# A change to a kernel

A Trainium2 kernel in Tile for eight cores. Each change is traced through the code before it is run; then its result is given, and at the end why.

## The inputs

From the reference program:

~~~python
D_MODEL = 1024
BATCH = 1
SEQ = 256
DEPTH = 1
CHUNK = 64
Q_BLOCK = 128
EPS = 1e-6
M_HEADS = 4
M_DK = 128
M_DV = 256
M_QK = M_HEADS * M_DK
M_V = M_HEADS * M_DV
CONV_W = 4
D_HEADS = 8
D_DH = 64
D_QK = D_HEADS * 2 * D_DH
D_V = D_HEADS * 2 * D_DH
X_HEADS = 4
X_DH = D_MODEL // X_HEADS
N_MEM = 256
N_EXPERTS = 32
TOP_K = 4
D_FF = D_MODEL
SWIGLU_LIMIT = 7.0
SWIGLU_ALPHA = 1.702
N_BRANCHES = 2
IN_SIZES = [M_QK, M_QK, M_V, M_V, 2 * M_HEADS, D_QK, D_QK, D_V, N_BRANCHES * D_MODEL]
N_IN = sum(IN_SIZES)
IN_SPLITS = np.cumsum(IN_SIZES[:-1]).tolist()
kernel_name = "hybrid_mlstm_diffattn_moe_stream_block"
_drawn_inputs = setup_float32
def setup_float32(seed: int = 0) -> dict:
    key = jax.random.key(0)
    ks = jax.random.split(key, 32)
    f32 = jnp.float32
    D, E, L = D_MODEL, N_EXPERTS, DEPTH
    def nrm(k, shape, scale):
        return jax.random.normal(k, shape, f32) * scale
    def gain(k, shape):
        return 1.0 + nrm(k, shape, 0.02)
    f_bias = jnp.broadcast_to(jnp.linspace(3.0, 6.0, M_HEADS, dtype=f32), (L, M_HEADS))
    b_if = jnp.concatenate([nrm(ks[3], (L, M_HEADS), 0.1), f_bias + nrm(ks[4], (L, M_HEADS), 0.1)], axis=-1)
    return {
        "x": nrm(ks[0], (BATCH, SEQ, D), 1.0),
        "mem": nrm(ks[1], (BATCH, N_MEM, D), 1.0),
        "norm_mix": gain(ks[2], (L, D)),
        "w_in": nrm(ks[5], (L, D, N_IN), D ** -0.5),
        "conv_w": nrm(ks[6], (L, CONV_W, 2 * M_QK), CONV_W ** -0.5),
        "b_if": b_if,
        "mlstm_gain": gain(ks[7], (L, M_HEADS, M_DV)),
        "diff_lambda": nrm(ks[8], (L, 4, D_DH), 0.1),
        "diff_gain": gain(ks[9], (L, 2 * D_DH)),
        "w_branch_m": nrm(ks[10], (L, M_V, D), M_V ** -0.5),
        "w_branch_d": nrm(ks[11], (L, D_V, D), D_V ** -0.5),
        "b_gate": nrm(ks[12], (L, N_BRANCHES * D), 0.1),
        "w_out": nrm(ks[13], (L, D, D), D ** -0.5),
        "norm_xattn": gain(ks[14], (L, D)),
        "norm_mem": gain(ks[15], (L, D)),
        "wq_x": nrm(ks[16], (L, D, D), D ** -0.5),
        "wkv_x": nrm(ks[17], (L, D, 2 * D), D ** -0.5),
        "wo_x": nrm(ks[18], (L, D, D), D ** -0.5),
        "norm_ffn": gain(ks[19], (L, D)),
        "w_router": nrm(ks[20], (L, D, E), D ** -0.5),
        "b_router": nrm(ks[21], (L, E), 0.01),
        "w_gu": nrm(ks[22], (L, E, D, 2 * D_FF), D ** -0.5),
        "b_gu": nrm(ks[23], (L, E, 2 * D_FF), 0.02),
        "w_dn": nrm(ks[24], (L, E, D_FF, D), D_FF ** -0.5),
        "b_dn": nrm(ks[25], (L, E, D), 0.02),
        "norm_final": gain(ks[26], (D,)),
    }
def setup_float32(seed=0):
    import zlib
    import numpy as np
    out = dict(_drawn_inputs(seed))
    spreads = {}
    factors = {'mlstm_gain': 2.921,
     'norm_xattn': 5.213,
     'norm_mem': 4.819,
     'b_router': 16.257,
     'b_gu': 21.649,
     'b_dn': 25.066,
     'norm_final': 7.897,
     'norm_ffn': 5.545}
    for name, (base, spread) in spreads.items():
        noise = np.random.default_rng([zlib.crc32(name.encode()), seed]).standard_normal(out[name].shape)
        drawn = base * np.exp(spread * noise) if base else spread * noise
        out[name] = __import__('jax').numpy.asarray(drawn.astype(out[name].dtype))
    for name, factor in factors.items():
        out[name] = (out[name] * factor).astype(out[name].dtype)
    return out
def setup_inputs():
    return {k: jnp.asarray(v).astype(jnp.bfloat16) for k, v in setup_float32(0).items()}
~~~

## The kernel

This version passes the check below. Parts that the changes do not touch are left out, as marked.

~~~python
import concourse.bass as bass
from concourse import mybir
AF = mybir.ActivationFunctionType
ALU = mybir.AluOpType
AX = mybir.AxisListType
F32 = mybir.dt.float32
BF = mybir.dt.bfloat16
HF = mybir.dt.float16
G = [list(range(8))]
EPS = 1e-6
CAP = 64
NEG = -1.0e30
MIDSZ = 56
EXPSZ = 138
AHEAD = 4
EARLYSZ = 74
GRP = ((0, 512), (512, 256), (768, 256))
def input_shard_spec():
    A = ("core_a", "core_b", "hbm")
    return {
        "w_gu": (None, A, None, None),
        "b_gu": (None, A, None),
# ... lines 23 to 31 left out
def kernel(tc, ins, outs):
    nc = tc.nc
    V, S, PE, GP = nc.vector, nc.scalar, nc.tensor, nc.gpsimd
    out = outs[0]
    def gather_all(dst, src, repeat=None, rearrange=None):
        kw = {"repeat": repeat} if repeat else {"rearrange": rearrange}
        if repeat == PMAJ:
            kw["sizes"] = {"k": 8}
        elif repeat == CMAJ:
            kw["sizes"] = {"c": 4}
        with tc.collective(replica_groups=G, shared_outs=[dst], sems=1) as cc:
            (recv,) = cc.sems
            inc = cc.remote_dma_broadcast_einops(dst, src, remote_sem=recv, **kw)
            cc.wait_inc(recv, inc, acquire=[dst])
    KMAJ = "R p f -> S p R f"
    CMAJ = "R (c r) f -> S r R c f"
    PMAJ = "R (q k) f -> S (R q) k f"
    with tc.sbuf_pool(name="const", bufs=1) as cp, tc.sbuf_pool(name="arena", bufs=1) as ar:
        def place(base, limit):
            pos = [base]
            def alloc(shape, dt, name):
                n = 1
                for s in shape[1:]:
                    n *= s
                n = (n * (4 if dt == F32 else 2) + 31) // 32 * 32
                t = ar.tile(shape, dt, name=name, offset=pos[0])
                pos[0] += n
                assert pos[0] <= limit, (name, pos[0], limit)
                return t
            return alloc, pos
        MID = MIDSZ * 1024
        TOP = MID + EXPSZ * 1024
        md, md_pos = place(0, MID)
# ... lines 65 to 70 left out
        rowsA = cp.tile([8, 128], BF, name="rowsA")
        nc.scalar.dma_start(out=rowsA[:], in_=ins["norm_mix"][0].rearrange("(k p) -> k p", p=128))
        bif8 = cp.tile([128, 8], BF, name="bif8")
        nc.scalar.dma_start(out=bif8[:], in_=ins["b_if"][0].partition_broadcast(128))
        nc.scalar.dma_start(out=wif8[:], in_=w_in[:, 3072:3080].rearrange("(k p) c -> p k c", p=128))
        mhalf = cp.tile([128, 2], F32, name="mhalf")
        GP.memset(mhalf[:], -0.5)
        warm = cp.tile([128, 2], F32, name="warm")
# ... lines 79 to 86 left out
        def load_in(dst, off, n):
            nc.sync.dma_start(out=dst, in_=w_in[:, bass.ds(off, n)].rearrange("(k p) c -> p k c", p=128))
# ... lines 89 to 93 left out
        rowsB = cp.tile([20, 128], BF, name="rowsB")
        rowsD = cp.tile([8, 128], BF, name="rowsD")
        small = []
        def bcast(name, dram_row, n):
            t = cp.tile([128, n], BF, name=name)
            small.append((t[:], dram_row.partition_broadcast(128)))
            return t
        def one_small():
            if small:
                d, a = small.pop(0)
                nc.sync.dma_start(out=d, in_=a)
        for g in range(2):
            small.append((rowsD[4 * g : 4 * g + 4, :], ins["conv_w"][0][:, bass.ds(h2 * 128 + g * 512, 128)]))
        rowsG = cp.tile([1, 512], BF, name="rowsG")
# ... lines 108 to 115 left out
        wr = cp.tile([128, 32], BF, name="wr")
        small.append((wr[:], ins["w_router"][0]))
        brb = bcast("brb", ins["b_router"][0], 32)
        rowsC = cp.tile([64, 128], BF, name="rowsC")
        small.append((rowsC[:], ins["b_gu"][0].rearrange("e (k p) -> (e k) p", p=128)))
        bdn = cp.tile([4, 1024], BF, name="bdn")
        small.append((bdn[:], ins["b_dn"][0]))
        rowsF = cp.tile([4, 256], BF, name="rowsF")
# ... lines 124 to 145 left out
        def load_w(name, dram, n, pm=True):
            t = md([128, 8, n], BF, name)
            nc.sync.dma_start(out=t[:], in_=dram.rearrange("(p k) c -> p k c" if pm else "(k p) c -> p k c", p=128))
            one_small()
            return t
# ... lines 151 to 172 left out
        def send(dst, src):
            if len(sent) % 2 == 0:
                one_small()
            d = nc.sync.dma_start(out=dst, in_=src)
            if len(sent) >= AHEAD:
                tc.add_manual_dep(d.ins, sent[-AHEAD].ins.name, mybir.DependencyInfo(mybir.DependencyClass.Sync, mybir.DependencyReason.DATA), reason="bounded DMA queue")
            sent.append(d)
        def stream(n):
            while ring and n:
                e, kind, k, o, _ = ring.pop(0)
                n -= 1
                if kind == 0:
                    t = ar.tile([128, 2048], BF, name=f"gu{e}_{k}", offset=MID + o)
# ... lines 186 to 188 left out
                elif e == 3:
# ... lines 190 to 192 left out
                    t = ar.tile([128, a, n], BF, name=f"dn{e}_{k}", offset=MID + o)
                    send(t[:], ins["w_dn"][0, e, r0 : r0 + 128 * a, c0 : c0 + n].rearrange("(a p) n -> p a n", p=128))
                    dn_t[e][k] = t
                else:
                    t = ar.tile([128, 1024], BF, name=f"dn{e}_{k}", offset=MID + o)
# ... lines 198 to 200 left out
        sc = cp
        ident = cp.tile([128, 128], BF, name="ident")
        GP.memset(ident[:], 1.0)
        GP.affine_select(out=ident[:], in_=ident[:], compare_op=ALU.is_equal, fill=0.0, base=0, pattern=[[-1, 128]], channel_multiplier=1)
        ident32 = er([128, 128], F32, "ident32")
        GP.tensor_copy(ident32[:], ident[:])
        ones_f = cp.tile([128, 128], F32, name="ones_f")
        GP.memset(ones_f[:], 1.0)
        tri1 = er([128, 128], F32, "tri1")
        GP.affine_select(out=tri1[:], in_=ones_f[:], compare_op=ALU.is_ge, fill=0.0, base=0, pattern=[[1, 128]], channel_multiplier=-1)
        ones_b = cp.tile([128, 128], BF, name="ones_b")
        GP.memset(ones_b[:], 1.0)
# ... lines 213 to 217 left out
        GP.memset(tri[:], 0.0)
        GP.affine_select(out=tri[:], in_=tri[:], compare_op=ALU.is_ge, fill=NEG, base=0, pattern=[[1, 128]], channel_multiplier=-1)
        def rsqrt(dst, src, n):
            V.tensor_scalar(out=dst, in0=src, scalar1=n * EPS, scalar2=None, op0=ALU.add)
            e = mhalf[0 : dst.shape[0], 0 : dst.shape[1]]
            GP.tensor_tensor(out=dst, in0=dst, in1=e, op=ALU.pow)
        def sig1(out_, t, num):
            V.scalar_tensor_tensor(out=out_, in0=t, scalar=1.0, in1=num, op0=ALU.add, op1=ALU.mult)
        with tc.psum_pool(name="ps1", bufs=1) as pp:
            def psum(shape, dt=F32, tag="p", bufs=2):
                return pp.tile(shape, dt, name=tag, tag=tag, bufs=bufs)
            def cols(rows, n, name):
                p = psum([128, n], BF, "tp", 1)
                PE.transpose(p[:], rows[:], ident[0:n, 0:n])
                t = cp.tile([128, n], F32, name=name)
                V.tensor_copy(t[:], p[:])
                return t
            junk = er([128, 1024], BF, "junk")
            junk2 = er([128, 1024], BF, "junk2")
            def norm_stats(src, nm):
                ss = sc.tile([128, 2], F32, name=nm + "_ss")
                V.scalar_tensor_tensor(out=junk2[:], in0=src[:, 0, :], scalar=1.0, in1=src[:, 0, :], op0=ALU.mult, op1=ALU.mult, accum_out=ss[:, 0:1])
                S.activation(junk[:], src[:, 1, :], AF.Square, accum_out=ss[:, 1:2])
                return ss
            def norm_rs(ss, nm):
                rs = sc.tile([128, 2], F32, name=nm + "_rs")
                rsqrt(rs[:], ss[:], 1024)
                return rs
            def norm_diag(rs, nm):
                dg = er([128, 2, 128], HF, nm + "_dg")
                for j in range(2):
                    V.tensor_scalar(out=dg[:, j, :], in0=identh[:], scalar1=rs[:, j : j + 1], scalar2=32.0, op0=ALU.mult, op1=ALU.mult)
                return dg
            def norm_T(src, dg, nm):
                T = er([128, 8, 256], HF, nm + "_T")
                pts = []
                for k2 in range(4):
                    pt = psum([128, 2, 256], F32, *(("nt", 2), ("att0", 1), ("nt", 2), ("att1", 1))[k2])
                    for kk in range(2):
                        k = 2 * k2 + kk
                        for j in range(2):
                            PE.matmul(pt[:, kk, j * 128 : (j + 1) * 128], lhsT=src[:, j, k * 128 : (k + 1) * 128], rhs=dg[:, j, :], start=True, stop=True)
                    pts.append(pt)
                return T, pts
            def norm_T_out(T, pts, gain, which):
                for k2 in which:
                    pt = pts[k2]
                    if k2 % 2 == 0:
                        V.tensor_tensor(out=T[:, 2 * k2 : 2 * k2 + 2, :], in0=pt[:], in1=gain[:, 2 * k2 : 2 * k2 + 2].unsqueeze(2).to_broadcast([128, 2, 256]), op=ALU.mult)
                    else:
                        for kk in range(2):
                            k = 2 * k2 + kk
                            S.activation(T[:, k, :], pt[:, kk, :], AF.Copy, scale=gain[:, k : k + 1])
            def proj_T(w, src_T, tag="pj"):
                p = psum([128, 256], F32, tag)
                for k in range(8):
                    PE.matmul(p[:], lhsT=w[:, k, :], rhs=src_T[:, k, :], start=(k == 0), stop=(k == 7))
                return p
            wrm = er([128, 512], BF, "wrm")
            V.memset(wrm[:], 0.0)
            def keep_warm(n, tag="tp", bufs=1):
                p = psum([128, 512], F32, tag, bufs)
                for _ in range(n):
                    PE.matmul(p[:], lhsT=wrm[:, 0:128], rhs=wrm[:], start=True, stop=True)
            stage1 = tc.manual_schedule(engines={mybir.EngineType.PE, mybir.EngineType.Activation, mybir.EngineType.DVE})
            stage1.__enter__()
            identh = cp.tile([128, 128], HF, name="identh")
# ... lines 285 to 292 left out
            bif32 = sc.tile([128, 2], F32, name="bif32")
# ... lines 294 to 303 left out
            gif = sc.tile([128, 2, 2], F32, name="gif")
            V.tensor_tensor(out=gif[:], in0=pif[:], in1=bif32[:].unsqueeze(1).to_broadcast([128, 2, 2]), op=ALU.add)
            fa = sc.tile([128, 2], F32, name="fa")
            V.scalar_tensor_tensor(out=fa[:], in0=gif[:, :, 1], scalar=-1.0, in1=gif[:, :, 1], op0=ALU.mult, op1=ALU.max)
            S.activation(fa[:], fa[:], AF.Exp, scale=-1.0)
            S.activation(fa[:], fa[:], AF.Ln, bias=1.0)
            lf = sc.tile([128, 2], F32, name="lf")
# ... lines 311 to 323 left out
            p = proj_T(wqk[0], hT)
            S.copy(zqk[:, 0, 3:259], p[:])
            pB = psum([128, 2], F32, "sc", 1)
            PE.matmul(pB[:], lhsT=tri1[:], rhs=lf[:], start=True, stop=False)
            PE.matmul(pB[:, 1:2], lhsT=ones_f[:], rhs=lf[:, 0:1], start=False, stop=True)
            Bcol = sc.tile([128, 2], F32, name="Bcol")
            acol = sc.tile([128, 2], F32, name="acol")
            V.tensor_tensor(out=acol[:], in0=gif[:, :, 0], in1=pB[:], op=ALU.subtract)
            V.tensor_copy(Bcol[:], pB[:])
            p = proj_T(wqk[1], hT)
            S.copy(zqk[:, 1, 3:259], p[:])
            par = psum([1, 256], F32, "tp", 1)
            for j in range(2):
# ... lines 337 to 339 left out
            def scores(j):
# ... lines 341 to 346 left out
                mx = sc.tile([128, 2], F32, name=f"dmx{j}")
                for c in range(2):
                    V.memset(ps_[c][0:64, kv - 64 : kv], NEG)
                    V.tensor_reduce(out=mx[:, c : c + 1], in_=ps_[c][:, 0:kv], axis=AX.X, op=ALU.max)
                V.tensor_scalar(out=mx[:], in0=mx[:], scalar1=-0.125, scalar2=None, op0=ALU.mult)
                return ps_, mx
            def expo(j, ps_, mx):
                kv = 128 * (j + 1)
                ee = er([128, 2, 256], HF, f"dee{j}")
                sm = sc.tile([128, 2], F32, name=f"dsm{j}")
                for c in range(2):
                    S.activation(ee[:, c, 0:kv], ps_[c][:, 0:kv], AF.Exp, bias=mx[:, c : c + 1], scale=0.125, accum_out=sm[:, c : c + 1])
                return ee, sm
# ... lines 360 to 372 left out
            ecol = sc.tile([128, 2], F32, name="ecol")
            V.tensor_tensor(out=ecol[:], in0=Bcol[:], in1=pm[:, 256:258], op=ALU.add)
            arg = er([128, 2, 128], F32, "darg")
            V.tensor_tensor(out=arg[:], in0=pm[:, 0:256].rearrange("p (a b) -> p a b", a=2), in1=tri[:].unsqueeze(1).to_broadcast([128, 2, 128]), op=ALU.add)
            sc0 = scores(0)
            Dm = er([128, 3, 128], F32, "Dm")
# ... lines 379 to 398 left out
            gains = sc.tile([128, 512], BF, name="gains")
            S.copy(gains[:], pgn[:])
            dl, mgain, dgain = gains[:, 0:256], gains[:, 256:384], gains[:, 384:512]
            mgh = sc.tile([128, 128], F32, name="mgh")
            GP.tensor_scalar(out=mgh[:], in0=mgain, scalar1=0.5, scalar2=None, op0=ALU.mult)
            lp = sc.tile([128, 2, 64], F32, name="lp")
            dl4 = dl.rearrange("p (a b c) -> p a b c", a=2, b=2)
            GP.tensor_tensor(out=lp[:], in0=dl4[:, :, 0, :], in1=dl4[:, :, 1, :], op=ALU.mult)
            dg8 = sc.tile([128, 128], F32, name="dg8")
# ... lines 408 to 420 left out
            ls = sc.tile([128, 2], F32, name="ls")
            V.tensor_reduce(out=ls[:], in_=lp[:], axis=AX.X, op=ALU.add)
            S.activation(ls[:], ls[:], AF.Exp)
            Pm = er([128, 384], HF, "Pm")
            V.scalar_tensor_tensor(out=Pm[:], in0=pst[:], scalar=0.25 * 128 ** -0.5, in1=Dm[:].rearrange("p a b -> p (a b)"), op0=ALU.mult, op1=ALU.mult)
            S.copy(vd[:, 0, :], pvs[0][:, 256:384])
            S.copy(vd[:, 1, :], pvs[1][:, 256:384])
            S.copy(vext[:, 1, 0:256], pvs[1][:, 0:256])
            for j in range(2):
                S.activation(go[:, j, :], pvs[j][:, 384:512], AF.Tanh, scale=0.5)
                GP.tensor_tensor(out=go[:, j, :], in0=go[:, j, :], in1=mgh[:], op=ALU.mult)
                GP.tensor_tensor(out=go[:, j, :], in0=go[:, j, :], in1=mgh[:], op=ALU.add)
            nlam = sc.tile([128, 1], F32, name="nlam")
            V.tensor_scalar(out=nlam[:], in0=ls[:, 1:2], scalar1=ls[:, 0:1], scalar2=-0.2, op0=ALU.subtract, op1=ALU.add)
            paT = psum([128, 3, 128], HF, "tp", 1)
            aT = er([128, 3, 128], HF, "aT")
            for j in (1, 0):
# ... lines 438 to 443 left out
                aa = er([128, 256], HF, f"daa{j}")
                V.scalar_tensor_tensor(out=aa[:, 0:kv], in0=ee[:, 0, 0:kv], scalar=sm[:, 0:1], in1=t1[:, 0:kv], op0=ALU.mult, op1=ALU.add)
                for kk in range(j + 1):
                    b = 0 if j == 0 else 1 + kk
                    PE.transpose(paT[:, b, :], aa[:, kk * 128 : (kk + 1) * 128], identh[:])
            S.copy(aT[:], paT[:])
            mdg = norm_diag(norm_rs(ss_m, "m"), "m")
            hm = er([128, 2, 128], HF, "hm")
            hd = er([128, 2, 128], HF, "hd")
            junkm = er([128, 256], HF, "junkm")
            rd = sc.tile([128, 2, 4], F32, name="rd")
            s2 = sc.tile([128, 2, 2], F32, name="s2")
# ... lines 456 to 471 left out
            for j in range(2):
                S.activation(junkm[:], pns[j][:, 0:256], AF.Square, scale=rd[:, j, 0:1], accum_out=rd[:, j, 1:2])
            rsqrt(rd[:, :, 2], rd[:, :, 1], 256)
            for j in range(2):
                S.activation(junkm[:, 0:128], po[:, j, :], AF.Square, accum_out=s2[:, j, 0:1])
            rsqrt(s2[:, :, 1], s2[:, :, 0], 128)
            colB = cols(rowsB, 20, "colB")
            mT, mps = norm_T(mt, mdg, "m")
# ... lines 480 to 486 left out
            for j in range(2):
                V.scalar_tensor_tensor(out=hd[:, j, :], in0=po[:, j, :], scalar=s2[:, j, 1:2], in1=dg8[:], op0=ALU.mult, op1=ALU.mult)
                PE.transpose(ptd[:, j, :], hd[:, j, :], identh[:])
            mine1 = md([128, 512], HF, "mine1")
            S.copy(mine1[:, 0:256], pth[:].rearrange("p a b -> p (a b)"))
            V.tensor_copy(mine1[:, 256:512], ptd[:].rearrange("p a b -> p (a b)"))
            ag1_off = md_pos[0]
            ag1 = md([128, 8, 512], HF, "ag1")
            m2, _ = place(ag1_off, md_pos[0])
            xo = er([128, 2, 128], BF, "xo")
            V.tensor_copy(xo[:], xt[:, :, bass.ds(pid_v * 128, 128)])
            gather_all(ag1[:], mine1[:], repeat=PMAJ)
            norm_T_out(mT, mps, colB[:, 4:12], (0, 2))
            hbg = sc.tile([128, 2], F32, name="hbg")
            V.tensor_scalar(out=hbg[:], in0=colB[:, 0:2], scalar1=0.5, scalar2=None, op0=ALU.mult)
            tg = md([128, 2, 256], F32, "tg")
            for g in range(2):
                p = proj_T(wgt[g], hT)
                S.activation(tg[:, g, :], p[:], AF.Tanh, bias=hbg[:, g : g + 1], scale=0.5)
            pxo = psum([128, 2, 128], BF, "tp", 1)
            for j in range(2):
                PE.transpose(pxo[:, j, :], xo[:, j, :], ident[:])
            xTo = md([128, 256], F32, "xTo")
            V.tensor_copy(xTo[:], pxo[:].rearrange("p a b -> p (a b)"))
            pbm = psum([128, 256], F32, "pj")
# ... lines 512 to 514 left out
            for r in range(8):
                PE.matmul(pbd[:], lhsT=wbd[:, r, :], rhs=ag1[:, r, 256:512], start=(r == 0), stop=(r == 7))
            u1 = md([128, 256], F32, "u1")
            u2 = md([128, 256], F32, "u2")
            sig1(u1[:], tg[:, 0, :], pbm[:])
            sig1(u2[:], tg[:, 1, :], pbd[:])
            mine2 = md([128, 256], HF, "mine2")
            V.tensor_add(mine2[:], u1[:], u2[:])
            ag2 = md([128, 8, 256], HF, "ag2")
            gather_all(ag2[:], mine2[:], repeat=PMAJ)
            kx = md([128, 2, 256], HF, "kx")
            for d in range(2):
                p = psum([128, 256], F32, "pj")
                for k in range(8):
                    PE.matmul(p[:], lhsT=wkx[:, k, d * 128 : (d + 1) * 128], rhs=mT[:, k, :], start=(k == 0), stop=(k == 7))
                S.copy(kx[:, d, :], p[:])
            keep_warm(4)
            p = psum([128, 256], F32, "pj")
            for r in range(8):
                PE.matmul(p[:], lhsT=wou[:, r, :], rhs=ag2[:, r, :], start=(r == 0), stop=(r == 7))
            x1 = md([128, 256], F32, "x1")
            V.scalar_tensor_tensor(out=x1[:], in0=p[:], scalar=0.5, in1=xTo[:], op0=ALU.mult, op1=ALU.add)
            mine3 = md([128, 256], HF, "mine3")
            ag3 = md([128, 8, 256], HF, "ag3")
            ss3 = sc.tile([1, 256], F32, name="ss3")
            ag3s = sc.tile([8, 256], F32, name="ag3s")
            sq1 = md([128, 256], BF, "sq1")
            with tc.collective(replica_groups=G, shared_outs=[ag3[:], ag3s[:]], sems=2) as cc:
                V.tensor_scalar(out=mine3[:], in0=x1[:], scalar1=colB[:, 3:4], scalar2=None, op0=ALU.mult)
                inc0 = cc.remote_dma_broadcast_einops(ag3[:], mine3[:], remote_sem=cc.sems[0], repeat=KMAJ)
                S.activation(sq1[:], x1[:], AF.Square)
                pss = psum([1, 256], F32, "sc", 1)
                PE.matmul(pss[:], lhsT=ones_b[:, 0:1], rhs=sq1[:], start=True, stop=True)
                V.tensor_copy(ss3[:], pss[:])
                inc1 = cc.remote_dma_broadcast_einops(ag3s[:], ss3[:], remote_sem=cc.sems[1], repeat="R p f -> S (R p) f")
                cc.wait_inc(cc.sems[0], inc0, acquire=[ag3[:]])
                cc.wait_inc(cc.sems[1], inc1, acquire=[ag3s[:]])
            vx = md([128, 2, 128], HF, "vx")
            for j in range(2):
                p = psum([128, 128], F32, "pj")
# ... lines 555 to 557 left out
            gfo = sc.tile([128, 1], F32, name="gfo")
            V.tensor_scalar(out=gfo[:], in0=colB[:, 2:3], scalar1=32.0, scalar2=None, op0=ALU.mult)
            wrg = sc.tile([128, 32], F32, name="wrg")
# ... lines 561 to 564 left out
            rx = sc.tile([128, 2], F32, name="rx")
            prx = psum([128, 2], F32, "sc", 1)
            qx = m2([128, 2, 256], HF, "qx")
            for d in range(2):
                p = psum([128, 256], F32, "pj")
                for r in range(8):
                    PE.matmul(p[:], lhsT=wqx[:, r, d * 128 : (d + 1) * 128], rhs=ag3[:, r, 0:256], start=(r == 0), stop=(r == 7))
                if d == 0:
                    for j in range(2):
                        PE.matmul(prx[:, j : j + 1], lhsT=ag3s[:, j * 128 : (j + 1) * 128], rhs=ones_f[0:8, 0:1], start=True, stop=True)
                    rsqrt(rx[:], prx[:], 1024)
                    V.tensor_scalar(out=rx[:], in0=rx[:], scalar1=2.0, scalar2=None, op0=ALU.mult)
                if d == 0:
                    S.copy(qx[:, d, :], p[:])
                else:
                    V.tensor_copy(qx[:, d, :], p[:])
            psx = [psum([128, 256], F32, f"att{j}", 1) for j in range(2)]
            for j in range(2):
                for d in range(2):
                    PE.matmul(psx[j][:], lhsT=qx[:, d, j * 128 : (j + 1) * 128], rhs=kx[:, d, :], start=(d == 0), stop=(d == 1))
            xmx = sc.tile([128, 2], F32, name="xmx")
            px = m2([128, 2, 256], HF, "px")
            xsm = sc.tile([128, 2], F32, name="xsm")
            for j in range(2):
                V.tensor_reduce(out=xmx[:, j : j + 1], in_=psx[j][:], axis=AX.X, op=ALU.max)
                V.scalar_tensor_tensor(out=xmx[:, j : j + 1], in0=xmx[:, j : j + 1], scalar=-1.0, in1=rx[:, j : j + 1], op0=ALU.mult, op1=ALU.mult)
                S.activation(px[:, j, :], psx[j][:], AF.Exp, bias=xmx[:, j : j + 1], scale=rx[:, j : j + 1], accum_out=xsm[:, j : j + 1])
            V.reciprocal(xsm[:], xsm[:])
            ptx = psum([128, 2, 256], HF, "tp", 1)
            for j in range(2):
                V.tensor_scalar(out=px[:, j, :], in0=px[:, j, :], scalar1=xsm[:, j : j + 1], scalar2=None, op0=ALU.mult)
                for m in range(2):
                    PE.transpose(ptx[:, m, j * 128 : (j + 1) * 128], px[:, j, m * 128 : (m + 1) * 128], identh[:])
            pTx = m2([128, 2, 256], HF, "pTx")
            V.tensor_copy(pTx[:, 0], ptx[:, 0])
            S.copy(pTx[:, 1], ptx[:, 1])
            p = psum([128, 256], F32, "pj")
            for m in range(2):
                PE.matmul(p[:], lhsT=vx[:, m, :], rhs=pTx[:, m, :], start=(m == 0), stop=(m == 1))
            mine4 = md([128, 256], HF, "mine4")
            V.tensor_copy(mine4[:], p[:])
            ag4 = m2([128, 8, 256], HF, "ag4")
            gather_all(ag4[:], mine4[:], repeat=PMAJ)
            keep_warm(7)
            p = psum([128, 256], F32, "pj")
            for r in range(8):
                PE.matmul(p[:], lhsT=wox[:, r, :], rhs=ag4[:, r, :], start=(r == 0), stop=(r == 7))
            x2 = md([128, 256], F32, "x2")
            V.tensor_add(x2[:], p[:], x1[:])
            x2b = md([128, 256], HF, "x2b")
            sq2 = md([128, 256], BF, "sq2")
            mine5 = md([128, 256], HF, "mine5")
            mine5l = md([128, 2, 33], F32, "mine5l")
            ag5l = md([128, 8, 66], F32, "ag5l")
            ag5 = md([128, 8, 256], HF, "ag5")
            S.activation(sq2[:], x2[:], AF.Square)
            V.tensor_copy(x2b[:], x2[:])
            pr = psum([128, 2, 33], F32, "sc", 1)
            pt5 = psum([128, 2, 128], HF, "att0", 1)
            for j in range(2):
                PE.matmul(pr[:, j, 0:32], lhsT=x2[:, j * 128 : (j + 1) * 128], rhs=wrg[:], start=True, stop=True)
            for j in range(2):
                PE.matmul(pr[:, j, 32:33], lhsT=sq2[:, j * 128 : (j + 1) * 128], rhs=ones_b[:, 0:1], start=True, stop=True)
            for j in range(2):
                PE.transpose(pt5[:, j, :], x2b[:, j * 128 : (j + 1) * 128], identh[:])
            with tc.collective(replica_groups=G, shared_outs=[ag5l[:], ag5[:]], sems=2) as cc:
                V.tensor_copy(mine5l[:], pr[:])
                inc0 = cc.remote_dma_broadcast_einops(ag5l[:], mine5l[:].rearrange("p a b -> p (a b)"), remote_sem=cc.sems[0], repeat=KMAJ)
                S.copy(mine5[:], pt5[:].rearrange("p a b -> p (a b)"))
                inc1 = cc.remote_dma_broadcast_einops(ag5[:], mine5[:], remote_sem=cc.sems[1], repeat=KMAJ)
                cc.wait_inc(cc.sems[0], inc0, acquire=[ag5l[:]])
                rs2 = sc.tile([128, 2], F32, name="rs2")
                agl = ag5l[:].rearrange("p r (j n) -> p j n r", j=2)
                V.tensor_reduce(out=rs2[:].unsqueeze(2), in_=agl[:, :, 32:33, :], axis=AX.X, op=ALU.add)
                rsqrt(rs2[:], rs2[:], 1024)
                cc.wait_inc(cc.sems[1], inc1, acquire=[ag5[:]])
            keep_warm(24)
            stage1.__exit__(None, None, None)
            ustr = cp.tile([128, 128], BF, name="ustr")
            GP.affine_select(out=ustr[:], in_=ones_b[:], compare_op=ALU.is_gt, fill=0.0, base=0, pattern=[[1, 128]], channel_multiplier=-1)
            iota = cp.tile([128, CAP], F32, name="iota")
            GP.iota(iota[:], pattern=[[1, CAP]], base=-256, channel_multiplier=0, allow_small_or_imprecise_dtypes=True)
            rsel = cp.tile([128, 2, 32], BF, name="rsel")
            rtmp = cp.tile([128, 128], mybir.dt.int32, name="rtmp")
            GP.iota(rtmp[:], pattern=[[-1, 128]], base=128, channel_multiplier=1)
            GP.memset(rsel[:], 0.0)
            rt2 = cp.tile([128, 128], mybir.dt.int32, name="rt2")
            V.tensor_scalar(out=rt2[:, 0:16], in0=rtmp[:, 0:16], scalar1=15, scalar2=None, op0=ALU.bitwise_and)
            for j in range(2):
                V.tensor_scalar(out=rsel[:, j, 16 * j : 16 * j + 16], in0=rt2[:, 0:16], scalar1=0.0, scalar2=None, op0=ALU.is_equal)
            V.tensor_scalar(out=rt2[:], in0=rtmp[:], scalar1=31, scalar2=None, op0=ALU.bitwise_and)
            qsel = cp.tile([128, 128], F32, name="qsel")
            V.tensor_scalar(out=qsel[:], in0=rt2[:], scalar1=0.0, scalar2=None, op0=ALU.is_equal)
        MOELIM = md_pos[0] - 8 * 256 * 2 - 8 * 66 * 4
        mo, mo_pos = place(0, MOELIM)
        with tc.psum_pool(name="ps2", bufs=1) as pp:
            def psum(shape, dt=F32, tag="p", bufs=2):
                return pp.tile(shape, dt, name=tag, tag=tag, bufs=bufs)
            a2 = [mo([128, 2, g[1]], BF, f"a2{i}") for i, g in enumerate(GRP)]
            lsum = mo([128, 2, 33], F32, "lsum")
            V.tensor_reduce(out=lsum[:, :, 0:32], in_=agl[:, :, 0:32, :], axis=AX.X, op=ALU.add)
            lg = mo([128, 2, 32], F32, "lg")
            v8 = sc.tile([128, 2, 8], F32, name="v8")
            for j in range(2):
                V.scalar_tensor_tensor(out=lg[:, j, :], in0=lsum[:, j, 0:32], scalar=rs2[:, j : j + 1], in1=brb[:], op0=ALU.mult, op1=ALU.add)
                V.max(out=v8[:, j, :], in_=lg[:, j, :])
            lo = sc.tile([128, 2, 4], F32, name="lo")
            V.tensor_copy(lo[:], lg[:, :, bass.ds(pid_v * 4, 4)])
            mk = sc.tile([128, 2, 4], BF, name="mk")
            V.tensor_tensor(out=mk[:], in0=lo[:], in1=v8[:, :, 3:4].to_broadcast([128, 2, 4]), op=ALU.is_ge)
            ppos = psum([128, 2, 4], F32, "b", 4)
            PE.matmul(ppos[:, 0, :], lhsT=ustr[:], rhs=mk[:, 0, :], start=True, stop=True)
            PE.matmul(ppos[:, 1, :], lhsT=ones_b[:], rhs=mk[:, 0, :], start=True, stop=False)
            PE.matmul(ppos[:, 1, :], lhsT=ustr[:], rhs=mk[:, 1, :], start=False, stop=True)
            posm = sc.tile([128, 8], F32, name="posm")
            V.scalar_tensor_tensor(out=posm[:], in0=mk[:].rearrange("p a b -> p (a b)"), scalar=-256.0, in1=ppos[:].rearrange("p a b -> p (a b)"), op0=ALU.mult, op1=ALU.add)
            Ps = mo([128, 8, CAP], HF, "Ps")
            V.tensor_tensor(out=Ps[:], in0=iota[:].unsqueeze(1).to_broadcast([128, 8, CAP]), in1=posm[:].unsqueeze(2).to_broadcast([128, 8, CAP]), op=ALU.is_equal)
            Pg = mo([128, 2, 4 * CAP], HF, "Pg")
            Pf = Ps[:].rearrange("p (j e) s -> p j (e s)", j=2)
            for j in range(2):
                V.tensor_scalar(out=Pg[:, j, :], in0=Pf[:, j, :], scalar1=rs2[:, j : j + 1], scalar2=32.0, op0=ALU.mult, op1=ALU.mult)
            nv0 = sc.tile([128, 2], F32, name="nv0")
            V.tensor_scalar(out=nv0[:].unsqueeze(2), in0=v8[:, :, 0:1], scalar1=-1.0, scalar2=None, op0=ALU.mult)
            e4 = sc.tile([128, 2, 8], F32, name="e4")
            s4 = sc.tile([128, 2], F32, name="s4")
            cb = sc.tile([128, 2, 4], F32, name="cb")
            tgT = mo([128, 8, 4 * CAP], HF, "tgT")
            for k2 in range(4):
                pg = psum([128, 2, 4 * CAP], F32, "b", 4)
                for kk in range(2):
                    for j in range(2):
                        PE.matmul(pg[:, kk, :], lhsT=ag5[:, 2 * k2 + kk, j * 128 : (j + 1) * 128], rhs=Pg[:, j, :], start=(j == 0), stop=(j == 1))
                for kk in range(2):
                    k = 2 * k2 + kk
# ... lines 700 to 709 left out
            cbb = sc.tile([128, 2, 4], HF, name="cbb")
            V.tensor_copy(cbb[:], cb[:])
            Pw = mo([128, 8, 2, CAP], HF, "Pw")
            for o in range(2):
                GP.tensor_tensor(out=Pw[:, :, o, :], in0=Ps[:], in1=cbb[:].rearrange("p a b -> p (a b)").unsqueeze(2).to_broadcast([128, 8, CAP]), op=ALU.mult)
            pwT = mo([128, 4, 2, 128], HF, "pwT")
            ysb = [mo([128, 512], BF, f"ysb{a}") for a in range(3)]
# ... lines 717 to 722 left out
            cnt = sc.tile([1, 1], mybir.dt.int32, name="cnt")
            cntf = sc.tile([1, 1], F32, name="cntf")
            pcnt = psum([1, 4], F32, "y", 2)
            for j in range(2):
                PE.matmul(pcnt[:], lhsT=ones_b[:, 0:1], rhs=mk[:, j, :], start=(j == 0), stop=(j == 1))
            V.tensor_reduce(out=cntf[:], in_=pcnt[:], axis=AX.X, op=ALU.max)
            V.tensor_copy(cnt[:], cntf[:])
            def gate_up(e):
                pgt = [psum([128, 8, CAP], F32, "b", 4) for _ in range(2)]
                for h in range(2):
                    o = e * 16 + h * 8
                    PE.matmul(pgt[h][:], lhsT=rowsC[:], rhs=ident[0:64, o : o + 8].unsqueeze(2).to_broadcast([64, 8, CAP]), start=True, stop=False, skip_group_check=True)
                for k in range(8):
                    for f in range(16):
                        PE.matmul(pgt[f // 8][:, f % 8, :], lhsT=gu_t[e][k][:, f * 128 : (f + 1) * 128], rhs=tgT[:, k, e * CAP : (e + 1) * CAP], start=False, stop=(k == 7), skip_group_check=True)
                return pgt
            def swiglu(e, pgt, parts):
                gt, up, sg, act = gts[e % 2], ups[e % 2], sgs[e % 2], acs[e % 2]
                n = 8 // parts
                for i in range(parts):
                    f = slice(i * n, i * n + n)
                    V.tensor_scalar(out=gt[:, f], in0=pgt[0][:, f], scalar1=7.0, scalar2=None, op0=ALU.min)
                    S.activation(sg[:, f], gt[:, f], AF.Tanh, scale=0.851)
                    V.tensor_scalar(out=up[:, f], in0=pgt[1][:, f], scalar1=7.0, scalar2=-7.0, op0=ALU.min, op1=ALU.max)
                    V.scalar_tensor_tensor(out=up[:, f], in0=up[:, f], scalar=1.0, in1=gt[:, f], op0=ALU.add, op1=ALU.mult)
                    sig1(act[:, f], sg[:, f], up[:, f])
            selB = sc.tile([4, 4, CAP], BF, name="selB")
            GP.tensor_scalar(out=selB[:], in0=ident[0:4, 0:4].unsqueeze(2).to_broadcast([4, 4, CAP]), scalar1=2.0, scalar2=None, op0=ALU.mult)
            def down(e, each=None):
                py = psum([128, 512], F32, "y", 2)
                for hf in range(2):
                    PE.matmul(py[64 * hf : 64 * hf + 64, :], lhsT=selB[:, e, :], rhs=bdn[:, hf * 512 : (hf + 1) * 512], start=True, stop=False, skip_group_check=True)
                for k in range(8):
                    for hf in range(2):
                        PE.matmul(py[64 * hf : 64 * hf + 64, :], lhsT=acs[e % 2][:, k, :], rhs=dn_t[e][k][:, hf * 512 : (hf + 1) * 512], start=False, stop=(k == 7), skip_group_check=True)
                    if each:
                        each(k)
                S.activation(ysb[e][:], py[:], AF.Copy, scale=0.5)
            def scatter_prep():
                for e2 in range(2):
                    ptw = psum([128, 2, 256], HF, "y", 2)
                    for e in range(2):
                        for j in range(2):
                            PE.transpose(ptw[:, e, j * 128 : (j + 1) * 128], Pw[:, j * 4 + 2 * e2 + e].rearrange("p a b -> p (a b)"), identh[:])
                    for e in range(2):
                        V.tensor_copy(pwT[:, 2 * e2 + e].rearrange("p J (s q) -> p s J q", s=8), ptw[:, e].rearrange("p (s J q) -> p s J q", s=8, J=2))
            sel32 = sc.tile([128, 32], HF, name="sel32")
            x2own = mo([128, 8, 128], HF, "x2own")
            gfin = sc.tile([128, 256], BF, name="gfin")
            selF = sc.tile([4, 128], BF, name="selF")
            GP.tensor_copy(selF[:].rearrange("p (a b) -> p a b", a=4), ident[0:4, 0:4].unsqueeze(2).to_broadcast([4, 4, 32]))
            def own_rows():
                pgf = psum([128, 256], F32, "y", 2)
                PE.matmul(pgf[:], lhsT=selF[:], rhs=rowsF[:], start=True, stop=True)
                S.copy(gfin[:], pgf[:])
                V.tensor_copy(sel32[:], identh[:, bass.ds(inq_v * 32, 32)])
                V.tensor_copy(x2own[:], ag5[:, :, bass.ds(quad_v * 128, 128)])
            pas = [[None, None], [None, None]]
            def partial_init(J, tag, bufs):
                for hf in range(2):
                    pas[J][hf] = psum([128, 512], F32, tag, bufs)
            def scatter(e):
                for hf in range(2):
                    for J in range(2):
                        h = slice(64 * hf, 64 * hf + 64)
                        PE.matmul(pas[J][hf][:], lhsT=pwT[h, e, J, :], rhs=ysb[e][h, :], start=(e == 0), stop=(e == 3), skip_group_check=True)
# ... lines 789 to 802 left out
            posl = sc.tile([128, 2, 4], F32, name="posl")
            pose = sc.tile([128, 2], F32, name="pose")
            cbe = sc.tile([128, 2], F32, name="cbe")
            sele = sc.tile([64, 16], BF, name="sele")
            selBe = sc.tile([4, CAP], BF, name="selBe")
# ... lines 808 to 814 left out
            def more_tokens(e):
                V.tensor_copy(pose[:].unsqueeze(2), posl[:, :, bass.ds(e, 1)])
                V.tensor_copy(cbe[:].unsqueeze(2), cb[:, :, bass.ds(e, 1)])
                V.tensor_copy(selBe[:].unsqueeze(1), selB[:, bass.ds(e, 1), :])
                V.tensor_copy(sele[:], ident[0:64, bass.ds(e * 16, 16)])
                for j in range(2):
                    V.tensor_scalar(out=Pse[:, j, :], in0=iota[:], scalar1=pose[:, j : j + 1], scalar2=None, op0=ALU.is_equal)
                    V.tensor_scalar(out=Pge[:, j, :], in0=Pse[:, j, :], scalar1=rs2[:, j : j + 1], scalar2=32.0, op0=ALU.mult, op1=ALU.mult)
                    for o in range(2):
                        V.tensor_scalar(out=Pwe[:, j, o, :], in0=Pse[:, j, :], scalar1=cbe[:, j : j + 1], scalar2=None, op0=ALU.mult)
                pgt = [psum([128, 8, CAP], F32, "b", 4) for _ in range(2)]
                for k in range(8):
                    for j in range(2):
                        PE.matmul(pgt[0][:, k, :], lhsT=ag5[:, k, j * 128 : (j + 1) * 128], rhs=Pge[:, j, :], start=(k == 0 and j == 0), stop=(j == 1), skip_group_check=True)
                V.tensor_tensor(out=tgTe[:], in0=pgt[0][:], in1=gfff.unsqueeze(2).to_broadcast([128, 8, CAP]), op=ALU.mult)
                py = psum([128, 512], F32, "y", 2)
                ptw = psum([128, 256], HF, "y", 2)
# ... lines 832 to 834 left out
                for h in range(2):
                    PE.matmul(pgt[h][:], lhsT=rowsC[:], rhs=sele[:, h * 8 : h * 8 + 8].unsqueeze(2).to_broadcast([64, 8, CAP]), start=True, stop=False, skip_group_check=True)
                with tc.For_i(0, 8, 1) as k:
                    nc.gpsimd.dma_start(out=wte[:], in_=ins["w_gu"][0, bass.ds(e, 1), bass.ds(k * 128, 128), :].rearrange("a p n -> p (a n)"))
                    V.tensor_copy(tke[:].unsqueeze(1), tgTe[:, bass.ds(k, 1), :])
                    for f in range(16):
                        PE.matmul(pgt[f // 8][:, f % 8, :], lhsT=wte[:, f * 128 : (f + 1) * 128], rhs=tke[:], start=False, stop=False, skip_group_check=True)
                swiglu(1, pgt, 1)
                for hf in range(2):
                    PE.matmul(py[64 * hf : 64 * hf + 64, :], lhsT=selBe[:], rhs=bdn[:, hf * 512 : (hf + 1) * 512], start=True, stop=False, skip_group_check=True)
                with tc.For_i(0, 8, 1) as k:
                    nc.gpsimd.dma_start(out=wte[:, 0:1024], in_=ins["w_dn"][0, bass.ds(e, 1), bass.ds(k * 128, 128), :].rearrange("a p n -> p (a n)"))
                    V.tensor_copy(tke[:].unsqueeze(1), acs[1][:, bass.ds(k, 1), :])
                    for hf in range(2):
                        PE.matmul(py[64 * hf : 64 * hf + 64, :], lhsT=tke[:], rhs=wte[:, hf * 512 : (hf + 1) * 512], start=False, stop=False, skip_group_check=True)
# ... lines 850 to 854 left out
            ALL = (mybir.EngineType.PE, mybir.EngineType.Activation, mybir.EngineType.DVE, mybir.EngineType.Pool, mybir.EngineType.SP)
            many = nc.values_load(cnt[0:1, 0:1], engines=ALL, min_val=0, max_val=256, skip_runtime_bounds_check_because="a count of 256 tokens")
            with tc.If(many > CAP):
                V.tensor_copy(posl[:].rearrange("p a b -> p (a b)"), posm[:])
                with tc.For_i(0, 3, 1):
                    V.tensor_scalar(out=posl[:], in0=posl[:], scalar1=-float(CAP), scalar2=None, op0=ALU.add)
                    with tc.For_i(0, 4, 1) as e:
                        more_tokens(e)
            stage2 = tc.manual_schedule(engines={mybir.EngineType.PE, mybir.EngineType.Activation, mybir.EngineType.DVE})
            stage2.__enter__()
            p3 = gate_up(3)
            own_rows()
            pf = psum([128, 256], F32, "y", 2)
            for c in range(4):
                o = pf[32 * c : 32 * c + 32, :]
                PE.matmul(o.rearrange("p (a b) -> p a b", a=2), lhsT=sel32[:], rhs=x2own[:, 2 * c : 2 * c + 2, :], start=True, stop=False, tile_position=(0, 32 * c), skip_group_check=True)
            swiglu(3, p3, 2)
            with tc.collective(replica_groups=G, shared_outs=[t[:] for t in a2], sems=3) as cc:
                incs = []
                pys = [psum([128, 512], F32, t, b) for t, b in (("b", 4), ("b", 4), ("y", 2))]
                def down_part(g, ks):
                    n = GRP[g][1]
                    a = 1024 // n
                    if ks[0] == 0:
                        PE.matmul(pys[g][0:64, 0:n], lhsT=selB[:, 3, :], rhs=bdn[:, GRP[g][0] : GRP[g][0] + n], start=True, stop=False, skip_group_check=True)
                    for k in ks:
                        h = slice(64 * (k % 2), 64 * (k % 2) + 64)
                        PE.matmul(pys[g][h, 0:n], lhsT=acs[1][:, k, :], rhs=dn_t[3][(0, 4, 6)[g] + k // a][:, k % a, :], start=(k == 1), stop=(k >= 6), skip_group_check=True)
                    if ks[-1] == 7:
                        S.activation(ysl[g][:], pys[g][:, 0:n], AF.Copy, scale=0.5)
                def scatter_part(g):
                    c0, n = GRP[g]
                    hf, cl = c0 // 512, slice(c0 % 512, c0 % 512 + n)
                    for J in range(2):
                        PE.matmul(pas[J][hf][:, cl], lhsT=pwT[:, 3, J, :], rhs=ysl[g][:], start=False, stop=True, skip_group_check=True)
                    V.tensor_copy(pout[g][:, 0, :], pas[0][hf][:, cl])
                    S.copy(pout[g][:, 1, :], pas[1][hf][:, cl])
                    incs.append(cc.remote_dma_broadcast_einops(a2[g][:], pout[g][:], remote_sem=cc.sems[g], rearrange="R (S q) j f -> S (R q) j f"))
                def fill(n, g):
                    for _ in range(n):
                        PE.matmul(pys[g][:, 0:256], lhsT=ident[:], rhs=gains[:, 0:256], start=True, stop=True, skip_group_check=True)
                down(2, lambda k: fill(1, 1) if k > 3 else None)
                down_part(0, range(2))
                fill(1, 1)
                down_part(0, range(2, 4))
                scatter(2)
                down_part(0, range(4, 6))
                fill(1, 1)
                down_part(0, range(6, 8))
                fill(1, 1)
                down_part(1, range(4))
                scatter_part(0)
                down_part(1, range(4, 8))
                fill(1, 2)
                down_part(2, range(4))
                scatter_part(1)
                fill(1, 0)
                down_part(2, range(4, 8))
                fill(3, 0)
                scatter_part(2)
                fill(4, 0)
                for g, (c0, n) in enumerate(GRP):
                    cc.wait_inc(cc.sems[g], incs[g], acquire=[a2[g][:]])
                    for c in range(c0 // 256, (c0 + n) // 256):
                        for j in range(2):
                            PE.matmul(pf[32 * c : 32 * c + 32, :], lhsT=rsel[:, j, :], rhs=a2[g][:, j, 256 * c - c0 : 256 * c - c0 + 256], start=False, stop=(j == 1), tile_position=(0, 32 * c), skip_group_check=True)
            stage2.__exit__(None, None, None)
            fs = sc.tile([128, 2], F32, name="fs")
            junkf = mo([128, 256], BF, "junkf")
            S.activation(junkf[:], pf[:], AF.Square, accum_out=fs[:, 0:1])
            t6 = mo([128, 256], F32, "t6")
            V.scalar_tensor_tensor(out=t6[:], in0=pf[:], scalar=32.0, in1=gfin[:], op0=ALU.mult, op1=ALU.mult)
            pq = psum([128, 1], F32, "pa", 2)
            PE.matmul(pq[:], lhsT=qsel[:], rhs=fs[:, 0:1], start=True, stop=True)
            rsqrt(fs[:, 1:2], pq[:], 1024)
            mine6 = [mo([128, 256], BF, f"mine6{i}") for i in range(2)]
            ag6 = [ar.tile([32, 8, 256], BF, name=f"ag6{i}", offset=MID + 4096 * i) for i in range(4)]
            with tc.collective(replica_groups=G, shared_outs=[t[:] for t in ag6], sems=4) as cc:
                incs = []
                for c in range(4):
                    if c == 0:
                        V.tensor_scalar(out=mine6[0][0:64, :], in0=t6[0:64, :], scalar1=fs[0:64, 1:2], scalar2=None, op0=ALU.mult)
                    elif c == 2:
                        S.activation(mine6[1][64:128, :], t6[64:128, :], AF.Copy, scale=fs[64:128, 1:2])
                    incs.append(cc.remote_dma_broadcast_einops(ag6[c][:], mine6[c // 2][32 * c : 32 * c + 32, :], remote_sem=cc.sems[c], repeat="R r f -> S r R f"))
                for c in range(4):
                    cc.wait_inc(cc.sems[c], incs[c], acquire=[ag6[c][:]])
            for c in range(4):
                (nc.sync, nc.scalar)[c % 2].dma_start(
                    out=out[0, :, 256 * c : 256 * c + 256].rearrange("(s r) d -> r s d", s=8),
                    in_=ag6[c][:],
                )
~~~

## The check

Each version is built for the chip and then run in the instruction-level simulator with its race detector on. The run must end, and the outputs must be finite and agree with the reference within bounds. A version can fail by a data race, a semaphore race, a deadlock, NaN or inf, wrong values, a read of memory that it has not written, or a refusal by the build. The simulator fills memory that was never written with NaN and refuses most reads of bytes that still belong to an earlier tile. Tile gives a tile its slot at its first write; tiles of one tag take their slots in the order in which the code first writes them, while other ready work may be reordered; a deadlock over slots is found when the kernel is built.

## Change 1, to the kernel above

~~~diff
--- before.py
+++ after.py
@@ -613,10 +613,8 @@
             V.tensor_add(x2[:], p[:], x1[:])
             x2b = md([128, 256], HF, "x2b")
             sq2 = md([128, 256], BF, "sq2")
-            mine5 = md([128, 256], HF, "mine5")
-            mine5l = md([128, 2, 33], F32, "mine5l")
-            ag5l = md([128, 8, 66], F32, "ag5l")
-            ag5 = md([128, 8, 256], HF, "ag5")
+            mine5 = md([128, 388], HF, "mine5")
+            ag5 = md([128, 8, 388], HF, "ag5")
             S.activation(sq2[:], x2[:], AF.Square)
             V.tensor_copy(x2b[:], x2[:])
             pr = psum([128, 2, 33], F32, "sc", 1)
@@ -627,17 +625,13 @@
                 PE.matmul(pr[:, j, 32:33], lhsT=sq2[:, j * 128 : (j + 1) * 128], rhs=ones_b[:, 0:1], start=True, stop=True)
             for j in range(2):
                 PE.transpose(pt5[:, j, :], x2b[:, j * 128 : (j + 1) * 128], identh[:])
-            with tc.collective(replica_groups=G, shared_outs=[ag5l[:], ag5[:]], sems=2) as cc:
-                V.tensor_copy(mine5l[:], pr[:])
-                inc0 = cc.remote_dma_broadcast_einops(ag5l[:], mine5l[:].rearrange("p a b -> p (a b)"), remote_sem=cc.sems[0], repeat=KMAJ)
-                S.copy(mine5[:], pt5[:].rearrange("p a b -> p (a b)"))
-                inc1 = cc.remote_dma_broadcast_einops(ag5[:], mine5[:], remote_sem=cc.sems[1], repeat=KMAJ)
-                cc.wait_inc(cc.sems[0], inc0, acquire=[ag5l[:]])
-                rs2 = sc.tile([128, 2], F32, name="rs2")
-                agl = ag5l[:].rearrange("p r (j n) -> p j n r", j=2)
-                V.tensor_reduce(out=rs2[:].unsqueeze(2), in_=agl[:, :, 32:33, :], axis=AX.X, op=ALU.add)
-                rsqrt(rs2[:], rs2[:], 1024)
-                cc.wait_inc(cc.sems[1], inc1, acquire=[ag5[:]])
+            V.tensor_copy(mine5[:, 256:388].bitcast(F32), pr[:].rearrange("p a b -> p (a b)"))
+            S.copy(mine5[:, 0:256], pt5[:].rearrange("p a b -> p (a b)"))
+            gather_all(ag5[:], mine5[:], repeat=KMAJ)
+            rs2 = sc.tile([128, 2], F32, name="rs2")
+            agl = ag5[:, :, 256:388].bitcast(F32).rearrange("p r (j n) -> p j n r", j=2)
+            V.tensor_reduce(out=rs2[:].unsqueeze(2), in_=agl[:, :, 32:33, :], axis=AX.X, op=ALU.add)
+            rsqrt(rs2[:], rs2[:], 1024)
             keep_warm(24)
             stage1.__exit__(None, None, None)
             ustr = cp.tile([128, 128], BF, name="ustr")
@@ -905,10 +899,8 @@
                 down_part(1, range(4))
                 scatter_part(0)
                 down_part(1, range(4, 8))
-                fill(1, 2)
                 down_part(2, range(4))
                 scatter_part(1)
-                fill(1, 0)
                 down_part(2, range(4, 8))
                 fill(3, 0)
                 scatter_part(2)
~~~

### Trace

**Step 1. The hunks.**
- Hunk 1: `mine5` grows to [128, 388] HF, `ag5` to [128, 8, 388] HF. `mine5l` and `ag5l` go. Arena bytes from `md` are touched, and `MOELIM` depends on them.
- Hunk 2: `pr` (tag "sc") is copied to `mine5[:, 256:388].bitcast(F32)`, and `pt5` (tag "att0") to `mine5[:, 0:256]`. One `gather_all(..., repeat=KMAJ)` with one semaphore replaces a two-semaphore collective. `agl` becomes an F32 view of `ag5`, and the `rs2` lines move after the gather.
- Hunk 3: `fill(1, 2)` and `fill(1, 0)` go. They wrote `pys[2]` (tag "y", 2 bufs) and `pys[0]` (tag "b").

**Step 2. Does the space agree with `MOELIM`?** `alloc` rounds to 32 bytes.
- Old: `mine5` 256·2 = 512, `mine5l` 66·4 = 264 → 288, together 800. `ag5l` 8·66·4 = 2112 = 66·32, `ag5` 8·256·2 = 4096, together 6208.
- New: `mine5` 388·2 = 776 → 800. `ag5` 8·388·2 = 6208 = 194·32.

`md_pos[0]` ends at the same byte. `MOELIM = md_pos[0] - 8 * 256 * 2 - 8 * 66 * 4` subtracts 4096 + 2112 = 6208, which is exactly where the new `ag5` begins. The `mo` tiles therefore stay below `ag5`, which is still read in the second part. They may cover the 800 bytes of `mine5`, just as they could cover the two old send buffers. The allocator's limit is unaffected.

**Step 3. Is every byte of `mine5` written before it is sent?** The first copy takes `pr[:].rearrange("p a b -> p (a b)")`, 2·33 = 66 F32 elements or 264 bytes. The destination is columns 256 to 387, 132 HF elements or 264 bytes, so 66 F32. The start byte is 512, a multiple of 4, inside a tile whose offset is a multiple of 32 if the arena base is. The second copy writes 256 HF elements, bytes 0 to 511. Together they cover bytes 0 to 775 with no overlap. VectorE and ScalarE read different tags here, hence separate banks; `pr` and `pt5` were already read by these two engines. Within `pr`, columns 0–31 and 32 of both `j` come from the two unchanged matmul loops. Coverage is complete.

**Step 4. Does the gather send the right bytes and order them?** In `gather_all`, `kw = {"repeat": repeat}`. KMAJ matches neither PMAJ nor CMAJ, so no `sizes` are added. The pattern "R p f -> S p R f" has p = 128, f = 388, R = 8, and the destination is [128, 8, 388]. No group needs a size. Both sides are HF, so no cast is asked for.

Rank r lands at bytes 776·r: 0 for r = 0, 3104 for r = 4, 5432 for r = 7, ending at 6208. Slots are disjoint.

The removed waits were `cc.wait_inc(cc.sems[0], inc0, acquire=[ag5l[:]])` and the one on `sems[1]` for `ag5`. The new wait is `cc.wait_inc(recv, inc, acquire=[dst])`, with `dst` the whole `ag5[:]`. `recv` has a single broadcast's increments per core, and the wait takes the full `inc` returned. As the Trainium skill says in its DMA page, only the full count means all the data landed; one wait for that count covers both the logits and the activations. No partial count is used.

**Step 5. Are the half-precision containers harmful?** The low halves of F32 words, seen as fp16, can have an all-ones exponent and look like NaN. Does any printed compute instruction read columns 256:388 as HF? The readers of `ag5` are:
- `lhsT=ag5[:, 2 * k2 + kk, j * 128 : (j + 1) * 128]`, columns 0–127 and 128–255;
- `ag5[:, :, bass.ds(quad_v * 128, 128)]`, which stays in 0–255 if `quad_v` is 0 or 1 as it had to be for the 256-column tile;
- `more_tokens`, with the same j slices (that function is partly left out);
- `agl`, through F32.

Only the DMA carries these bytes under the HF type, with no arithmetic. Whether the simulator tests a plain move for NaN by dtype is not shown in the code. This stays a residual risk and no printed line turns it into a failure.

**Step 6. Is the `agl` view correct?** `ag5[:, :, 256:388].bitcast(F32)` has shape [128, 8, 66], rank step 776/4 = 194 F32 elements, start 512 bytes. The rearrangement gives [p, j, n, r] with steps 33, 1, 194.
- j = 0, n = 32, r = 0: byte 512 + 128 = 640.
- j = 1, n = 32, r = 7: byte 5432 + 512 + 4·65 = 6204, the last word of the tile.

This is the square sum that `pr[:, 1, 32:33]` put at index 65. All starts are multiples of 4, and the innermost bound 66 is inside the row. The reduce sums r, F32 to F32, shape [128, 2, 1], so no low-precision accumulation arises. The later `lsum` reduce over `agl[:, :, 0:32, :]` has the same steps and its output columns match. The view's dependence on `ag5` is through the same tile.

**Step 7. Order of the moved `rs2` lines.** The reduce comes after the gather, whose acquire covers its source. `rsqrt` runs VectorE then `GP.tensor_tensor` on SBUF operands `rs2` and `mhalf`; both are written. The stage's manual order on VectorE is copy, then reduce; the copy on ScalarE precedes the send in the code. Neither precedes its own producer: `pr` and `pt5` are finished by PE earlier in the code. `keep_warm(24)` uses tag "tp" and depends on none of this. No cycle appears.

**Step 8. Does `pys[2]` lose an initialisation?** `fill(1, 2)` wrote `pys[2][:, 0:256]` with `start=True`. After removal the first write is in `down_part(2, range(4))`: the bias matmul into `pys[2][0:64, 0:256]`, `start=True`. The bits of quadrants 0 and 1 are cleared and overwritten. Then k = 0 adds to rows 0–63; k = 1 has `start=(k == 1)`, overwriting rows 64–127; k = 2 adds below and k = 3 above. The second call runs k = 4 to 7, with stop at 6 and 7. All 128 rows by 256 columns are written before `S.activation(ysl[2][:], ...)`. As the PSUM page of the Trainium skill states, the clear covers the bank's written quadrants only, so k = 1 does not disturb rows 0–63.

**Step 9. Slot of `pys[2]`.** Tag "y" has 2 buffers. `pf` holds one to the end. The `py` of `down(2, ...)` takes the other and is released after `S.activation(ysb[e][:], py[:], ...)`, which precedes in both PE and ACT order. The first write of `pys[2]` still follows that `py`, merely a little later. No later "y" tile in this stage competes.

**Step 10. The removed `fill(1, 0)`.** `pys[0]` was already drained by `S.activation(ysl[0][:], ...)` at `down_part(0, range(6, 8))`. `fill(3, 0)` and `fill(4, 0)` still write it afterwards, ordered by its tile history, and nobody reads the result. Its PE neighbours are now `scatter_part(1)` then `down_part(2, range(4, 8))`, in different tiles. The fill carried no data.

**Step 11. Weighing.** No printed line yields a fault. The riskiest new access is the F32 view `agl` over the HF tile. It is closed by `acquire=[dst]` over all of `ag5` and by the 776-byte row, a multiple of 4. The main doubts left are the build's handling of a size-changing `bitcast` and a NaN test on moved fp16 bytes. Neither is established by the code, so the forecast is a pass.

Verdict before the run: it passes the check (chance of passing: 73 in 100).

### Result

The version produced NaN or inf.

~~~text
concourse.bass_interp.WorkerFailure: Worker process crashed during simulation: 2 (exit code 1), 4 (exit code 1)
Worker 2 raised bass_rust.NonfiniteError: mine5_960 has 271 nan elements, 0.5456668814432989%
(The other workers' errors are in this exception's `raised`, and on stderr.)
~~~

## Trying a fix

Step 5 of the trace named this fault as a residual risk. The message's 271 elements at 0.5456668814432989% give 49664 = 128·388, every element of `mine5` counted as HF. Low halves of the F32 sums read as fp16 NaNs. The packed message needs a dtype under which both parts stay finite.

~~~diff
--- before.py
+++ after.py
@@ -614,6 +614,6 @@
             x2b = md([128, 256], HF, "x2b")
             sq2 = md([128, 256], BF, "sq2")
-            mine5 = md([128, 388], HF, "mine5")
-            ag5 = md([128, 8, 388], HF, "ag5")
+            mine5 = md([128, 194], F32, "mine5")
+            ag5f = md([128, 8, 194], F32, "ag5f")
             S.activation(sq2[:], x2[:], AF.Square)
             V.tensor_copy(x2b[:], x2[:])
@@ -626,9 +626,10 @@
             for j in range(2):
                 PE.transpose(pt5[:, j, :], x2b[:, j * 128 : (j + 1) * 128], identh[:])
-            V.tensor_copy(mine5[:, 256:388].bitcast(F32), pr[:].rearrange("p a b -> p (a b)"))
-            S.copy(mine5[:, 0:256], pt5[:].rearrange("p a b -> p (a b)"))
-            gather_all(ag5[:], mine5[:], repeat=KMAJ)
+            V.tensor_copy(mine5[:, 128:194], pr[:].rearrange("p a b -> p (a b)"))
+            S.copy(mine5[:, 0:128].bitcast(HF), pt5[:].rearrange("p a b -> p (a b)"))
+            gather_all(ag5f[:], mine5[:], repeat=KMAJ)
+            ag5 = ag5f[:, :, 0:128].bitcast(HF)
             rs2 = sc.tile([128, 2], F32, name="rs2")
-            agl = ag5[:, :, 256:388].bitcast(F32).rearrange("p r (j n) -> p j n r", j=2)
+            agl = ag5f[:, :, 128:194].rearrange("p r (j n) -> p j n r", j=2)
             V.tensor_reduce(out=rs2[:].unsqueeze(2), in_=agl[:, :, 32:33, :], axis=AX.X, op=ALU.add)
             rsqrt(rs2[:], rs2[:], 1024)
~~~

An F32 word is NaN or inf only if its exponent is all ones. For an fp16 pair that needs an all-ones fp16 exponent in the high half, which finite activations never have; the sums stay true F32. Rows remain 776 bytes and totals 800 and 6208, so `MOELIM` holds. New risks are the HF view of an F32 tile, indexed by `quad_v`, and a left-out reader of `ag5`. Both look small. Chance of passing: 85 in 100.

The patched version passed the check.

The run confirms that the packed message passes once `mine5` and `ag5f` are declared F32; the patched version was not run on a chip. Bytes, row pitch and order are as before, so the patch quiets the check rather than changing data. It gives up no part of the change. The HF view of `ag5f` with the `quad_v` offset held too. The hunk that removed the two fills was never run alone.

## Why change 1 failed

The F32 words packed into `mine5` were tested for non-finite values as HF, the type in which the tile was declared and sent. The message names the tile, and its percentage counts all 128·388 HF elements. It names no instruction, but the send is the only printed access that covers the whole tile under that type. Before the change the logits sat in F32 `mine5l` and the activations in HF `mine5`.

On a chip the broadcast only moves these bytes and every printed compute instruction reads them under their true type, so only the checker objects.

The trace in hindsight. Step 5 reached the place and closed it wrongly. It said that low halves "can have an all-ones exponent and look like NaN", left open whether a plain move is tested, and then counted that open question as no failure: "no printed line turns it into a failure". The printed lines allow a count: 128·66 = 8448 low halves, about one in 32 with all five exponent bits set if the low bits are spread evenly, so about 264 on each core. Non-finite HF values in the tile were thus practically certain, and the check lists NaN or inf as a failure without limiting it to arithmetic or to the outputs.

Step 11 then put the riskiest access at the view `agl`, though the send of `mine5` comes before it, and forecast a pass because the code did not establish the NaN test. The byte sums of steps 2, 3 and 6 hold, and the patched version rests on them.

To carry over. When a change packs words of one float type into a tile of another through `bitcast`, as F32 into fp16 here, ask how many elements would read as NaN or inf under the type in which the tile is declared and sent, and treat a plain send of that tile as a read the simulator tests.
